# A change to a kernel

A Trainium2 kernel in Tile. Each change is traced through the code before it is run; then its result is given, and at the end why.

## The inputs

From the reference program:

~~~python
D_MODEL = 1024
BATCH = 1
SEQ = 512
DEPTH = 2
HEAD_DIM = 64
D_FF = 2816
ROPE_THETA = 10000.0
NORM_EPS = 1e-6
NEG_INF = -1e30
A_HEADS = 4
A_VDIM = 2 * HEAD_DIM
A_OUT = A_HEADS * A_VDIM
A_QBLOCK = 128
A_SIZES = (2 * A_HEADS * HEAD_DIM, 2 * A_HEADS * HEAD_DIM, A_OUT)
A_COLS = sum(A_SIZES)
B_HEADS = 8
B_DIM = B_HEADS * HEAD_DIM
B_W_RANK = 64
B_A_RANK = 64
B_G_RANK = 128
B_GN_EPS = 64e-5
B_SIZES = (B_DIM, B_DIM, B_DIM, B_W_RANK, B_A_RANK, B_G_RANK)
B_COLS = sum(B_SIZES)
AB_COLS = A_COLS + B_COLS
C_HEADS = 8
C_KV_GROUPS = 2
C_HPG = C_HEADS // C_KV_GROUPS
C_OUT = C_HEADS * HEAD_DIM
C_KVW = C_KV_GROUPS * HEAD_DIM
CMP_BLOCK = 32
CMP_STRIDE = 16
CMP_HIDDEN = 256
SLC_BLOCK = 64
N_SELECT = 16
WINDOW = 512
C_QBLOCK = 64
FORCE_BONUS = 1e4
C_SIZES = (C_OUT, C_KVW, C_KVW, C_KVW, C_KVW, C_KVW, C_KVW, 3 * C_HEADS)
C_COLS = sum(C_SIZES)
D_HEADS = 4
D_QK = 64
D_V = 128
D_OUT = D_HEADS * D_V
D_CHUNK = 64
D_CONV = 4
D_COLS = sum(D_SIZES)
~~~

The reference program's inputs, by name, type and shape:

~~~text
x: float32 [1, 512, 1024]
ffa_norm: float32 [2, 1024]
ffa_gate: float32 [2, 1024, 2816]
ffa_up: float32 [2, 1024, 2816]
ffa_down: float32 [2, 2816, 1024]
mix_norm: float32 [2, 1024]
ffb_norm: float32 [2, 1024]
ffb_gate: float32 [2, 1024, 2816]
ffb_up: float32 [2, 1024, 2816]
ffb_down: float32 [2, 2816, 1024]
ab_w_in: float32 [1, 1024, 3328]
ab_w_out: float32 [1, 1024, 1024]
diff_lam: float32 [1, 4, 64]
diff_subln: float32 [1, 128]
rwkv_mu: float32 [1, 1792]
rwkv_w0: float32 [1, 512]
rwkv_w2: float32 [1, 64, 512]
rwkv_a0: float32 [1, 512]
rwkv_a2: float32 [1, 64, 512]
rwkv_g2: float32 [1, 128, 512]
rwkv_kk: float32 [1, 512]
rwkv_ka: float32 [1, 512]
rwkv_rk: float32 [1, 8, 64]
rwkv_lnw: float32 [1, 512]
rwkv_lnb: float32 [1, 512]
cd_w_in: float32 [1, 1024, 2848]
cd_w_out: float32 [1, 1024, 1024]
nsa_pe_k: float32 [1, 32, 64]
nsa_w1_k: float32 [1, 2048, 256]
nsa_w2_k: float32 [1, 256, 64]
nsa_pe_v: float32 [1, 32, 64]
nsa_w1_v: float32 [1, 2048, 256]
nsa_w2_v: float32 [1, 256, 64]
mlstm_conv_w: float32 [1, 4, 512]
mlstm_conv_b: float32 [1, 512]
mlstm_ig_b: float32 [1, 4]
mlstm_fg_b: float32 [1, 4]
mlstm_norm: float32 [1, 512]
final_norm: float32 [1024]
~~~

## The kernel

This version passes the check below. Parts that the changes do not touch are left out, as marked.

~~~python
import math
from contextlib import ExitStack, contextmanager, nullcontext
import numpy as np
import concourse.bass as bass
import concourse.tile as tile
from concourse import mybir
F32 = mybir.dt.float32
FR = mybir.dt.float32r
BF = mybir.dt.bfloat16
AF = mybir.ActivationFunctionType
ALU = mybir.AluOpType
AX = mybir.AxisListType
P = 128
T = 512
NT = T // P
D = 1024
KD = D // P
DFF = 2816
NF = DFF // P
HF = NF // 2
EPS = 1e-6
NEG = -1e30
LC = 64
NCH = T // LC
EH = math.exp(-0.5)
N_CMP = 31
LEVELS = (2, 4, 8, 16)
def _rope(pos):
    inv = (10000.0 ** (-np.arange(0, 64, 2, dtype=np.float32) / 64)).astype(np.float32)
    ang = np.asarray(pos, np.float32)[:, None] * inv[None, :]
    ang = np.concatenate([ang, ang], axis=-1).astype(np.float32)
    sgn = np.concatenate([-np.ones(32, np.float32), np.ones(32, np.float32)])
    cos, sin = np.cos(ang).T, np.sin(ang).T
    return np.tile(cos, (2, 1)), np.tile(sin, (2, 1)), np.tile(sin * sgn[:, None], (2, 1))
def _pack(parts):
    cols, at = [], {}
    n = 0
    for name, a in parts:
        a = np.asarray(a, np.float32).reshape(P, -1)
        at[name] = (n, a.shape[1])
        n += a.shape[1]
        cols.append(a)
    return np.ascontiguousarray(np.concatenate(cols, axis=1)), at
def _constants():
# ... lines 45 to 55 left out
    rwkv = [
# ... lines 57 to 61 left out
        ("reset", np.tile((np.arange(T) % LC != 0), (P, 1))),
    ]
    end = 16 * np.arange(N_CMP) + 31
    ccos, csin, _ = _rope(end)
# ... lines 66 to 75 left out
CONST = _constants()
HALF = (slice(0, 64), slice(64, 128))
LAM0 = 0.8 - 0.6 * math.exp(-0.3 * 0)
H64 = lambda ap: ap.rearrange("p (c t) -> p c t", t=LC)
BUFS = {
    "": {"raw": 3, "wsp": 3, "tmp": 3},
    "ffn": {"xi": NT, "xn": 2, "g": 2, "u": 2, "hhi": HF, "hlo": HF},
    "m0": {"rkv": 4, "wag": 2, "tr": 4, "pc": 2, "AR": 2, "Sr0": 2, "Sr1": 2, "X": 3, "Y": 2, "w1": 2, "S": 7, "Sq": 2,
           "bonus": 1, "dq": 1, "dk": 1, "sm_m": 4, "sm_e": 2, "smT": 1, "z": 4, "ss": 2, "junk": 1},
    "m1": {"mqk": 4, "og": 4, "pair": 2, "mz": 3, "pe": 2, "pe_raw": 2, "nqs": 2, "nk": 2, "nkl": 2, "nv": 2, "ce": 2, "cst": 2, "nz": 3, "ethi": 2,
           "etlo": 2, "sm_m": 2, "sm_e": 5, "mvt": 1, "junk": 2},
}
BANKS = {"mm": 2, "s": 2, "t": 2, "ov": 1, "ms": 1}
TURNS = ("mm", "s", "t", "ov", "mm", "s", "t", "ms")
STREAMS0 = {"mm": "mm", "pi": "s", "s": "t", "pc": "ov", "py": "ms", "aux": "ms"}
STREAMS1 = {"aux": "ms", **{n: n for n in BANKS}}
AHEAD = {"inv": 200, "chain": 700}
AHEAD1 = {"k": 20, "comp": 100, "head": 50}
# ... lines 94 to 96 left out
ORDER1 = [("v", 0), ("kvc", 0), ("k", 0), ("q", 0), ("q", 1), ("comp", 0), ("gates", 0), ("v", 1), ("q", 2),
          ("q", 3), ("og", 0), ("k", 1), ("nsa", 3), ("qk", 0), ("qk", 1), ("qk", 2), ("nsa", 2), ("og", 1), ("og", 2),
          ("qk", 3), ("og", 3), ("act", 0), ("val", 0), ("head", 0), ("nsa", 1), ("val", 1), ("head", 1), ("nsa", 0), ("val", 2),
          ("head", 2), ("val", 3), ("head", 3), ("outc", 0), ("outm", 0)]
OUT_LAST = ORDER1[-1][0]
SCALE_DVE = ((1, 1), (3, 1))
class Trunk:
    def __init__(self, ctx, tc, a):
        self.tc, self.nc, self.a = tc, tc.nc, a
        nc = self.nc
        pool = lambda name, bufs, **kw: ctx.enter_context(tc.tile_pool(name=name, bufs=bufs, **kw))
# ... lines 108 to 113 left out
        self.ps = pool("ps", 1, space=bass.MemoryType.PSUM)
        self.x, self.vecs = [None] * KD, {}
        self.xw = [None] * KD
        self.rstd = None
        self.table, self.looked_up = None, []
        self.norm_next = True
        arr, at = CONST["main"]
        main = self.cp.tile([P, arr.shape[1]], F32, name="c_main")
        self.main = lambda name: main[:, at[name][0]:at[name][0] + P]
        self.ident, self.ones, self.causal_t = self.main("ident"), self.main("ones"), self.main("causal_t")
        self.load_main = lambda c0, c1: nc.sync.dma_start(main[:, c0:c1], a["c_main"][:, c0:c1])
        self.eps = self.cp.tile([P, 1], F32, name="eps")
        nc.vector.memset(self.eps, EPS)
        self.identb = self.cp.tile([P, P], BF, name="identb")
        self.causal = self.cp.tile([P, 2 * P], BF, name="causal")
    @contextmanager
    def phase(self, name, streams):
        with self.tc.tile_pool(name=name, bufs=1, reuse_waits="tile") as pool:
            self.pool, self.streams, self.turn, self.bufs = pool, streams, 0, BUFS[name]
            yield pool
    def psum(self, stream="mm"):
        if isinstance(self.streams, dict):
            tag = self.streams[stream]
        elif stream == "aux":
            tag = TURNS[-1]
        else:
            tag = self.streams[self.turn % len(self.streams)]
            self.turn += 1
        return self.ps.tile([P, T], F32, name="ps", tag="ps_" + tag, bufs=BANKS[tag])
    def temp(self):
        return self.tmp.tile([P, T], F32, name="t", tag="t")
    def tile(self, name, shape=(P, T), dt=F32):
        return self.pool.tile(list(shape), dt, name=name, bufs=self.bufs.get(name, 1))
    def behind(self, ins, before):
        for b in before:
            self.tc.add_manual_dep(ins.ins, b.ins.name, mybir.DependencyInfo(
                mybir.DependencyClass.NoSync, mybir.DependencyReason.DATA), reason="table")
        return ins
    def act(self, *args, **kw):
        ins = self.nc.scalar.activation(*args, **kw)
        if self.table is not None:
            self.behind(ins, [self.table])
        self.looked_up.append(ins)
    def use_table(self, name):
        load = self.nc.scalar.preload_act_table_set(name)
        self.table = self.behind(load, self.looked_up)
        self.looked_up = []
    def log_exp_table(self):
        self.use_table("natural_log_exp_and_others")
    def load_const(self, pool, name):
        arr, at = CONST[name]
        t = pool.tile([P, arr.shape[1]], F32, name=f"c_{name}")
        self.nc.sync.dma_start(t, self.a[f"c_{name}"])
        return {k: t[:, o:o + n] for k, (o, n) in at.items()}, at
    def load_vectors(self, rows, dma):
        nc = self.nc
        total = sum(n for _, _, n in rows)
        vr = self.tile("vr", (total, P))
# ... lines 172 to 177 left out
        vecs = self.cp.tile([P, total], F32, name="vecs_" + rows[0][0])
        nc.vector.tensor_copy(vecs, p[:, :total])
        n0 = 0
        for name, _, n in rows:
            self.vecs[name] = vecs[:, n0:n0 + n]
            n0 += n
    def late_vectors(self):
# ... lines 185 to 201 left out
        ], self.nc.gpsimd.dma_start)
    def vec(self, name, i):
        return self.vecs[name][:, i:i + 1]
    def mm3(self, out, w, x, start, stop):
        mm = self.nc.tensor.matmul
        mm(out, w[0], x[0], start=start, stop=False)
        mm(out, w[0], x[1], start=False, stop=False)
        mm(out, w[1], x[0], start=False, stop=stop)
    def weights(self, srcs, shape):
        nc = self.nc
        n = shape[0] * shape[1]
        view = lambda t: t[:, :n].rearrange("p (k c) -> p k c", k=shape[0])
        raw = self.raw.tile([P, D], F32, name="wraw")
        if sum(src[1].shape[-1] * src[1].shape[0] for src in srcs) < shape[1] * P:
            nc.gpsimd.memset(raw, 0.0)
        for c, src, *r0 in srcs:
            r0 = r0[0] if r0 else 0
            nc.sync.dma_start(view(raw)[r0:r0 + src.shape[0], :, c:c + src.shape[-1]], src)
        hi = self.wsp.tile([P, D], FR, name="whi")
        lo = self.wsp.tile([P, D], FR, name="wlo")
        nc.scalar.activation(hi[:, :n], raw[:, :n], AF.Copy)
        nc.vector.tensor_sub(lo[:, :n], raw[:, :n], hi[:, :n].bitcast(F32))
        return view(hi), view(lo)
    def column_weights(self, w, *cols):
        if len(cols) == 1 and isinstance(cols[0], int):
            cols = ((0, cols[0], P),)
        return self.weights([(o, w[:, c:c + n].rearrange("(k p) c -> p k c", p=P)) for o, c, n in cols], (KD, P))
    def split_x(self, src, k, scale=None):
        nc = self.nc
        hi = self.xwp.tile([P, T], FR, name="xhi", tag="xhi")
        lo = self.xwp.tile([P, T], FR, name="xlo", tag="xlo")
        if scale is None:
            nc.scalar.activation(hi, src, AF.Copy)
            nc.vector.tensor_sub(lo, src, hi.bitcast(F32))
        else:
            nc.scalar.activation(hi, src, AF.Copy, scale=scale)
            nc.vector.scalar_tensor_tensor(lo, src, scale, hi.bitcast(F32), op0=ALU.mult, op1=ALU.subtract)
        return hi, lo
    def set_x(self, k, xt, norm=None):
        nc = self.nc
        self.x[k], self.norm_next = xt, norm is not None
        if norm is not None:
            self.xw[k] = self.split_x(xt, k, norm(k))
        self.add_square(k)
        if k == KD - 1 and norm is not None:
            self.set_rstd()
    def add_square(self, k):
        nc = self.nc
        sq = self.temp()
        nc.scalar.activation(sq, self.x[k], AF.Square)
        if k == 0:
            self.acc = sq
        else:
            (nc.gpsimd if self.norm_next else nc.vector).tensor_add(self.acc, self.acc, sq)
    def set_rstd(self):
        nc = self.nc
        p = self.psum("aux")
        with self.tc.high_priority(-20):
            nc.tensor.matmul(p, self.ones, self.acc, start=True, stop=True)
        s = self.temp()
        self.act(s, p, AF.Sqrt, bias=self.eps, scale=1.0 / D)
        self.rstd = self.cp.tile([P, T], F32, name="rstd")
        nc.vector.reciprocal(self.rstd, s)
    def load_x(self, norm, first=()):
        nc, a = self.nc, self.a
        self.load_main(0, P)
        xs = [self.tile("xi", (P, D)) for t in range(NT)]
        nc.sync.dma_start(xs[0], a["x"][0, :P, :])
        self.load_vectors([("ffa", a["ffa_norm"].rearrange("l (r p) -> (l r) p", p=P), 16)], nc.sync.dma_start)
        for t in range(1, NT):
            nc.sync.dma_start(xs[t], a["x"][0, t * P:(t + 1) * P, :])
        ps = [self.psum("mm" if k < KD - 1 else "aux") for k in range(KD)]
        for k, p in enumerate(ps):
            for t in range(NT):
                nc.tensor.transpose(p[:, t * P:(t + 1) * P], xs[t][:, k * P:(k + 1) * P], self.ident)
        def keep(k):
            self.x[k] = self.xp.tile([P, T], F32, name="x")
            nc.scalar.activation(self.x[k], ps[k], AF.Copy)
        self.ready = []
        for k, p in enumerate(ps):
            self.xw[k] = self.split_x(p, k, norm(k))
            if k < len(first):
                self.ready.append(self.column_weights(first[k], 0))
                keep(k)
        for k in range(len(first), KD):
            keep(k)
    def after_load(self):
        nc = self.nc
        self.load_main(P, 4 * P)
        for k in range(KD):
            self.add_square(k)
        self.set_rstd()
        nc.vector.tensor_copy(self.identb, self.ident)
        nc.vector.memset(self.causal[:, :P], 0.0)
        nc.vector.tensor_copy(self.causal[:, P:], self.main("causal"))
        self.late_vectors()
    def ffn(self, wg, wu, wd, norm, load=None, out=None):
        nc = self.nc
        with self.phase("ffn", TURNS if load is None else TURNS[:-1]):
            if load is not None:
                self.load_x(load, (wg, wu))
            for half in range(2):
                hs = []
                for i in range(HF):
# ... lines 306 to 309 left out
                    for k0, k1 in ((0, cut), (cut, KD)):
                        for p, w in zip((pg, pu), ws):
                            for k in range(k0, k1):
                                self.mm3(p, (w[0][:, k], w[1][:, k]), self.xw[k], k == 0, k == KD - 1)
                    if self.rstd is None:
                        self.after_load()
                    g = self.tile("g")
                    nc.vector.tensor_mul(g, pg, self.rstd)
                    self.act(g, g, AF.Silu)
                    u = self.tile("u")
                    nc.vector.tensor_mul(u, pu, self.rstd)
                    nc.vector.tensor_mul(u, u, g)
                    hi, lo = self.tile("hhi", dt=FR), self.tile("hlo", dt=FR)
                    nc.scalar.activation(hi, u, AF.Copy)
                    nc.vector.tensor_sub(lo, u, hi.bitcast(F32))
                    hs.append((hi, lo))
                for dp in range(0, KD, 2):
                    pd = [self.psum(), self.psum()]
                    for i0 in range(0, HF, 4):
                        n = min(4, HF - i0)
                        r0 = (half * HF + i0) * P
                        w = self.weights([(0, wd[r0:r0 + n * P, dp * P:dp * P + 256].rearrange(
                            "(k p) c -> p k c", p=P))], (n, 256))
                        for j, p in enumerate(pd):
                            for i in range(n):
                                self.mm3(p, (w[0][:, i, j * P:j * P + P], w[1][:, i, j * P:j * P + P]), hs[i0 + i],
                                         i0 + i == 0, i0 + i == HF - 1)
                    for j, p in enumerate(pd):
                        x = self.x[dp + j]
                        nc.vector.scalar_tensor_tensor(x, p, 0.5, x, op0=ALU.mult, op1=ALU.add)
                        if half:
                            self.set_x(dp + j, x, norm)
                            if out is not None:
                                self.finish_part(dp + j)
            if out is not None:
                self.finish(out)
    def project(self, *cols):
        w = self.column_weights(self.w_in, *cols)
        p = self.psum("mm")
        for k in range(KD):
            self.mm3(p, (w[0][:, k], w[1][:, k]), self.xw[k], k == 0, k == KD - 1)
        return p
    def scaled(self, name, *cols, scale=None):
        p = self.project(*cols)
        t = self.tile(name) if name else self.temp()
        if scale is None:
            self.nc.vector.tensor_mul(t, p, self.rstd)
        else:
            self.nc.vector.scalar_tensor_tensor(t, p, scale, self.rstd, op0=ALU.mult, op1=ALU.mult)
        return t
    def out_project(self, w, rows, outs, last, norm, ring=None):
        nc = self.nc
        os_, ws = [], []
        if ring:
            ohi, olo = [self.tile(ring, (P, 2, T), FR).rearrange("p a t -> p (a t)") for _ in range(2)]
        else:
            ohi = self.wsp.tile([P, D], FR, name="whi")
            olo = self.wsp.tile([P, D], FR, name="wlo")
# ... lines 368 to 375 left out
        for d in range(KD):
# ... lines 377 to 381 left out
            if last:
                self.set_x(d, x, norm)
    def out_project4(self, w, r0, rows, outs, parts, last, norm):
        nc = self.nc
        os_ = list(zip(*[sum(t, []) for t in parts]))
# ... lines 387 to 401 left out
    def rope(self, t, out):
        nc = self.nc
        sw = self.temp()
        for b in range(4):
            nc.sync.dma_start(sw[b * 32:b * 32 + 32, :], t[(b ^ 1) * 32:(b ^ 1) * 32 + 32, :])
        nc.vector.tensor_mul(sw, sw, self.trig["sin"])
        nc.vector.tensor_mul(out, t, self.trig["cos"])
        nc.vector.tensor_add(out, out, sw)
        return out
    def to_tokens(self, t, out, stream, rows=P):
        nc = self.nc
        p = self.psum(stream)
        for i in range(NT):
            nc.tensor.transpose(p[:, i * rows:(i + 1) * rows], t[:rows, i * P:(i + 1) * P], self.ident[:rows, :rows])
        nc.scalar.activation(out, p[:, :NT * rows].rearrange("p (a b) -> p a b", b=rows), AF.Copy)
        return out
    def to_columns(self, toks, stream):
        p = self.psum(stream)
        for i, t in enumerate(toks):
            self.nc.tensor.transpose(p[:, i * P:(i + 1) * P], t, self.ident)
        return p
    def softmax_rows(self, score, G, i, z):
# ... lines 424 to 434 left out
        m = self.tile("sm_m", (P, 4))
        nc.vector.tensor_reduce(m[:, :G], s[:, :G * n].rearrange("p (h t) -> p h t", t=n), AX.X, ALU.max, negate=True)
        e = self.tile("sm_e")
# ... lines 438 to 440 left out
    def transpose_rows(self, e, n, stream):
        nc = self.nc
        p = self.psum(stream)
        for j in range(n):
            nc.tensor.transpose(p[:, j * P:(j + 1) * P], e[:, j * P:(j + 1) * P], self.ident)
        t = self.tile("smT", (P, NT, P))
        nc.vector.tensor_copy(t[:, :n, :].rearrange("p a b -> p (a b)"), p[:, :n * P])
        return t
    def mix0(self, norm):
        a = self.a
        self.w_in, w_out = a["ab_w_in"][0], a["ab_w_out"][0]
        with self.phase("m0", STREAMS0):
# ... lines 453 to 456 left out
            self.dkl = [self.tile("dkl", (P, 2, T), FR)]
# ... lines 458 to 483 left out
    def shifted(self, c0, row, name):
        nc = self.nc
        p = self.project(c0)
        pr = self.tile("pr", (P, T + 1))
        nc.vector.memset(pr[:, 0:1], 0.0)
        nc.vector.tensor_mul(pr[:, 1:], p, self.rstd)
        t = self.temp()
        nc.scalar.activation(t, pr[:, :T], AF.Copy, scale=self.vec("mu", row))
        out = self.tile(name)
        nc.vector.scalar_tensor_tensor(out, pr[:, 1:], self.mu1[:, row:row + 1], t, op0=ALU.mult, op1=ALU.add)
        return out
    def rwkv_low(self):
        nc = self.nc
        self.mu1 = self.tile("mu1", (P, 14))
        nc.vector.tensor_scalar(self.mu1, self.vecs["mu"], -1.0, 1.0, op0=ALU.mult, op1=ALU.add)
        self.gneps = self.tile("gneps", (P, 2))
        nc.vector.memset(self.gneps[:, 0:1], 64e-5)
        nc.vector.memset(self.gneps[:, 1:2], 1e-12)
        wa = self.shifted(6 * T, 12, "wa")
        gl = self.shifted(6 * T + P, 13, "gl")
        self.act(wa[:64, :], wa[:64, :], AF.Tanh)
        self.act(gl, gl, AF.Sigmoid)
        return wa, gl
    def rwkv_in(self, hp):
        return {"in": [self.shifted((3 + i) * T + hp * P, 4 * i + hp, "rkv") for i in range(3)]}
    def rwkv_prep(self, hp, R, low):
        nc = self.nc
        mm = nc.tensor.matmul
# ... lines 512 to 515 left out
        wag = R["wag"] = self.tile("wag", (P, 2, P))
# ... lines 517 to 521 left out
        sig = self.tile("tr")
        self.act(sig, p, AF.Sigmoid, bias=self.vec("w0", hp))
        p = self.psum("pi")
        mm(p, wag[64:, 0, :], wa[64:, :], start=True, stop=True)
        av = self.tile("tr")
        self.act(av, p, AF.Sigmoid, bias=self.vec("a0", hp))
        yield
        self.log_exp_table()
        s = self.tile("tr")
        nc.vector.tensor_tensor_scan(s, K0["reset"], sig, 0.0, ALU.mult, ALU.add)
        end = H64(s)[:, :, LC - 1:LC]
        pc = R["pc"] = self.tile("pc", (P, NCH))
        self.act(pc, end.rearrange("p c o -> p (c o)"), AF.Exp, scale=-EH)
        d = self.tile("tr")
        nc.vector.tensor_sub(H64(d), H64(s), end.to_broadcast([P, NCH, LC]))
        AR = R["AR"] = self.tile("AR", (P, NCH, P))
        BK = R["BK"] = self.tile("BK", (P, NCH, P))
        self.act(s, d, AF.Exp, scale=-EH)
        nc.vector.tensor_mul(AR[:, :, LC:], H64(r), H64(s))
        nc.vector.tensor_sub(sig, d, sig)
        self.act(sig, sig, AF.Exp, scale=-EH)
        self.act(d, d, AF.Exp, scale=EH)
        sq = s
        nc.scalar.activation(sq, k, AF.Square, scale=self.vec("kk", hp))
# ... lines 546 to 548 left out
        self.act(sq, p, AF.Ln, bias=self.gneps[:, 1:2])
        self.act(sq, sq, AF.Exp, scale=-0.5)
# ... lines 551 to 563 left out
        bonus = R["bonus"] = self.tile("bonus")
        nc.vector.tensor_mul(bonus, p, v)
    def rwkv_inverse(self, R):
        nc = self.nc
        mm = nc.tensor.matmul
        K0 = self.k0
        AR, BK = R["AR"], R["BK"]
# ... lines 571 to 574 left out
        for j in range(2):
            Sa.append(self.tile(f"Sa{j}", square))
            Sr.append(self.tile(f"Sr{j}", square))
# ... lines 578 to 587 left out
        A, X, Y = [self.tile(n, square) for n in "AXY"]
# ... lines 589 to 593 left out
        def products(lhs, rhs):
            p = self.psum("pi")
            for c in range(NCH):
                for h in HALF:
                    mm(p[h, c * LC:(c + 1) * LC], lhs[h, c, :], rhs[h, c, :], start=True, stop=True)
            return H64(p)
        for li in range(len(LEVELS)):
            yield
            p = products(A, X)
            W = self.tile("W", square)
            nc.vector.tensor_mul(W, p, bc(K0["lev"][:, li * LC:(li + 1) * LC]))
            p = products(Y, W)
            X2, Y2 = self.tile("X", square), self.tile("Y", square)
            nc.vector.tensor_add(X2, X, p)
            nc.vector.transpose(flat(Y2), flat(X2))
            X, Y = X2, Y2
        lo, hi = [(slice(b, b + 32), slice(64 + b, 96 + b)) for b in (0, 32)]
        half = lambda p, rows: p[rows, :NCH * 32].rearrange("p (c x) -> p c x", x=32)
        yield
        Q = self.tile("W", square)[:, :, :32]
# ... lines 614 to 626 left out
    def rwkv_chain(self, hp, R, low):
        nc = self.nc
        mm = nc.tensor.matmul
# ... lines 630 to 633 left out
        BT = self.tile("BT", (P, NCH, P))
# ... lines 635 to 639 left out
        UV = self.tile("UV", (P, NCH, P))
        vs = self.tile("BV").rearrange("p (m o t) -> p m o t", o=2, t=LC)
# ... lines 642 to 657 left out
        BV = self.tile("BV")
        nc.scalar.activation(BV, p, AF.Copy)
        S, Ss = None, []
        for c in range(NCH):
            w1 = BV[:, c * LC:(c + 1) * LC]
            if S is not None:
# ... lines 664 to 666 left out
                w2 = self.tile("w1", (P, LC))
# ... lines 668 to 674 left out
            if c < NCH - 1:
# ... lines 676 to 678 left out
                S2 = self.tile("S", (P, LC))
# ... lines 680 to 682 left out
                else:
                    sd = self.tile("Sq", (P, LC))
# ... lines 685 to 687 left out
                S = S2
        py = self.psum("py")
# ... lines 690 to 697 left out
        y, q = self.tile("BV"), self.tile("W", (P, NCH, LC)).rearrange("p c x -> p (c x)")
# ... lines 699 to 705 left out
        self.act(q, p, AF.Ln, bias=self.gneps[:, 0:1], scale=1.0 / 64)
        self.act(q, q, AF.Exp, scale=-0.5)
# ... lines 708 to 711 left out
        out = self.tile("ob")
        nc.vector.tensor_mul(out, p, y)
        return out
    def diff_lambda(self):
# ... lines 716 to 719 left out
        ls = self.tile("ls", (P, 2))
# ... lines 721 to 723 left out
        self.nlam = self.tile("nlam", (P, 1))
        nc.vector.tensor_sub(self.nlam, ls[:, 1:2], ls[:, 0:1])
        nc.vector.tensor_scalar(self.nlam, self.nlam, -LAM0, None, op0=ALU.add)
        self.sub8 = self.tile("sub8", (P, 1))
        nc.vector.tensor_scalar(self.sub8, self.vec("subln", 0), 1.0 - LAM0, None, op0=ALU.mult)
    def diff_in(self, h):
# ... lines 730 to 732 left out
        q = self.tile("dq", (P, 2, T), FR)
        for c, rows in enumerate(HALF):
# ... lines 735 to 738 left out
        k, kl = self.tile("dk", (P, 2, T), FR), self.dkl[0]
        for c, rows in enumerate(HALF):
# ... lines 741 to 743 left out
        v = self.to_tokens(self.scaled(None, 2 * T + h * P), self.tile("vtok", (P, NT, P)), "s")
        return q, k, kl, v
    def diff_attend(self, q, k, kl, v):
        nc = self.nc
        mm = nc.tensor.matmul
        on = self.tile("on", (P, NT, P))
        for i in range(NT):
            n = (i + 1) * P
            z = self.tile("z", (P, 2))
            def score(c):
                def emit(out, j, start, stop):
                    mm(out, q[:, c, i * P:n], k[:, c, :n], start=start, stop=False)
                    mm(out, q[:, c, i * P:n], kl[:, c, :n], start=False, stop=stop)
                return emit
# ... lines 758 to 767 left out
            ss = self.tile("ss", (P, 1))
            nc.scalar.activation(on[:, i, :], po[:, :P], AF.Square, accum_out=ss)
            self.act(ss, ss, AF.Ln, bias=self.eps, scale=1.0 / P)
            self.act(ss, ss, AF.Exp, scale=-0.5)
            nc.vector.tensor_scalar(on[:, i, :], po[:, :P], ss, None, op0=ALU.mult)
        p = self.to_columns([on[:, i, :] for i in range(NT)], "s")
        out = self.tile("oa")
        nc.vector.tensor_scalar(out, p, self.sub8, None, op0=ALU.mult)
        return out
    def mix1(self, norm):
        a = self.a
        self.w_in, w_out = a["cd_w_in"][0], a["cd_w_out"][0]
        with self.phase("m1", STREAMS1):
            self.k1, _ = self.load_const(self.pool, "nsa")
            self.trig, _ = self.load_const(self.pool, "rope")
            N, M = {"q": self.tile("nq", (P, 4, T))}, {}
            N["out"], N["blk"] = self.tile("oc", (P, 4, T)), self.tile("blk", (P, 4, P))
            self.nc.gpsimd.memset(N["blk"], 0.0)
            for step, i in ORDER1:
                with self.tc.high_priority(AHEAD1[step]) if AHEAD1.get(step) else nullcontext():
                    self.mix1_step(step, i, N, M, w_out, norm)
    def mix1_step(self, step, i, N, M, w_out, norm):
        if step == "gates":
            M["gates"] = self.mix1_gates()
            N["gates"] = M["gates"][0]
        elif step == "k":
            N["k", i] = self.nsa_keys(self.scaled(None, (768, 1024)[i]))
        elif step == "v":
            N["v", i] = self.nsa_values(self.scaled(None, (896, 1152)[i]))
        elif step == "q":
            self.rope(self.scaled(None, (0, 64 * i, 64), (64, 256 + 64 * i, 64), scale=0.125), N["q"][:, i, :])
        elif step == "kvc":
            self.nc.gpsimd.memset(N["out"], 0.0)
            N["c"] = self.compress([self.scaled(None, 512 + j * P) for j in range(2)], N["out"].rearrange("p a t -> p (a t)"))
        elif step == "comp":
            self.nsa_compress(N)
        elif step == "nsa":
            self.nsa_rows(N, i)
        elif step == "qk":
            M["qk", i] = self.mlstm_in(i)
        elif step == "og":
            M["og", i] = self.scaled("og", 2336 + i * P)
        elif step == "act":
            self.use_table("silu_and_others")
            for t in (M["qk", j] for j in range(4)):
                self.act(t, t, AF.Silu)
            self.use_table("sigmoid_and_others")
            for t in (M["og", j] for j in range(4)):
                self.act(t, t, AF.Sigmoid)
            self.log_exp_table()
        elif step == "val":
            M["vt", i] = self.mlstm_values(i)
        elif step == "head":
            M["om", i] = self.mlstm_head(i, M["gates"], [M["qk", j] for j in range(4)], M["vt", i], M["og", i])
        elif step == "outm":
            parts = [self.halves(self.tile("pair", (P, 2, T), FR)) for _ in range(2)], [[self.tile("mqk", dt=FR)] for _ in range(4)]
            self.out_project4(w_out, T, P, [M["om", k] for k in range(4)], parts, OUT_LAST == step, norm)
        else:
            parts = [[self.halves(self.tile(n, shape, FR)) for _ in range(2)]
                     for n, shape in (("nv", (P, NT, 2, 2, 64)), ("nk", (P, 2, T)))]
            self.out_project4(w_out, 0, 64, [N["out"][:, k] for k in range(4)], parts, OUT_LAST == step, norm)
    def halves(self, t):
        names = " ".join("abcd"[:len(t.shape) - 1])
        t = t.rearrange(f"p {names} -> p ({names})")
        return [t[:, :T], t[:, T:]]
    def mix1_gates(self):
        nc, a = self.nc, self.a
        g = self.scaled(None, (0, 1280, 24), (32, 2328, 4), (64, 2332, 4))
        bias = self.tile("gbias", (P, 1))
# ... lines 837 to 839 left out
        gt = self.to_tokens(g, self.tile("gt", (P, NT, 24)), "s", rows=24)
        li, lf = self.temp()[:4, :], self.temp()[:4, :]
        y, b = self.tile("pm", (P, T + 3))[:4, :T], self.tile("dm")[:4, :]
        m = self.tile("fm", (4, T))
# ... lines 844 to 847 left out
        self.act(lf, lf, AF.Exp, scale=-1.0)
        self.act(lf, lf, AF.Ln, bias=1.0)
# ... lines 850 to 855 left out
        ccol = self.to_tokens(li, self.tile("ccol", (P, NT, 4)), "s", rows=4)
        mcol = self.to_tokens(b, self.tile("mcol", (P, NT, 4)), "s", rows=4)
        self.act(mcol, mcol, AF.Exp, scale=-1.0)
        return gt, m, ccol, mcol
    def mlstm_in(self, i):
        nc = self.nc
        p = self.project(1304 + i * P)
        pr = self.tile("pm", (P, T + 3))
        nc.vector.memset(pr[:, :3], 0.0)
        nc.vector.tensor_mul(pr[:, 3:], p, self.rstd)
        t = self.tile("mqk")
        nc.scalar.activation(t, pr[:, :T], AF.Identity, scale=self.vec("cw", i), bias=self.vec("cb", i))
        for j in range(1, 4):
            nc.vector.scalar_tensor_tensor(t, pr[:, j:j + T], self.vec("cw", 4 * j + i), t, op0=ALU.mult, op1=ALU.add)
        return t
    def mlstm_values(self, h):
        v = self.scaled(None, 1816 + h * P)
        vt = self.tile("mvt", (P, NT, P + 1))
        self.nc.vector.memset(vt[:, :, P:], 1.0)
        self.to_tokens(v, vt[:, :, :P], "ms")
        return vt
    def mlstm_head(self, h, gates, qk, vt, og):
        nc = self.nc
        mm = nc.tensor.matmul
        _, m, ccol, mcol = gates
        rows = HALF[h % 2]
        q, k = qk[h // 2][rows], qk[2 + h // 2][rows]
        p = self.psum("ms")
        mm(p, self.ident[:4, h:h + 1].to_broadcast([4, P]), m, start=True, stop=True)
        pm = self.tile("pm", (P, T + 3))[:, :T]
        nc.scalar.activation(pm, p, AF.Copy)
        dm = self.tile("dm")
        nc.vector.tensor_sub(dm.rearrange("p (a b) -> p a b", b=P), pm.rearrange("p (a b) -> p a b", b=P),
                             self.causal_t[:, None, :].to_broadcast([P, NT, P]))
        ws = []
        for r in range(NT):
            s0 = r * P
            if r % 2 == 0:
                pair = self.tile("pair", (P, 2, T))
            w = pair[:, r % 2]
            c = ccol[:, r, h:h + 1]
            self.act(w[:, s0:s0 + P], dm[:, s0:s0 + P], AF.Exp, bias=c, scale=-1.0)
            if r < NT - 1:
                self.act(w[:, s0 + P:], pm[:, s0 + P:], AF.Exp, bias=c, scale=-1.0)
            p = self.psum("ms")
            mm(p[:, s0:], k[:, s0:s0 + P], q[:, s0:], start=True, stop=True)
            nc.vector.scalar_tensor_tensor(w[:, s0:], p[:, s0:], 0.125, w[:, s0:], op0=ALU.mult, op1=ALU.mult)
            ws.append(w)
        hn = self.tile("hn", (P, NT, P))
        z = self.tile("mz", (P, 2, NT))
        for s in range(NT):
            p = self.psum("ms")
            for r in range(s + 1):
                mm(p[:, :P + 1], ws[r][:, s * P:(s + 1) * P], vt[:, r, :], start=r == 0, stop=r == s)
            zs = z[:, 0, s:s + 1]
            nc.scalar.activation(zs, p[:, P:P + 1], AF.Abs)
            nc.vector.tensor_max(zs, zs, mcol[:, s, h:h + 1])
            nc.vector.reciprocal(zs, zs)
            nc.vector.tensor_scalar(hn[:, s, :], p[:, :P], zs, None, op0=ALU.mult)
            junk = self.tile("junk", (P, P))
            nc.scalar.activation(junk, hn[:, s, :], AF.Square, accum_out=z[:, 1, s:s + 1])
        self.act(z[:, 1, :], z[:, 1, :], AF.Ln, bias=self.eps, scale=1.0 / P)
        self.act(z[:, 1, :], z[:, 1, :], AF.Exp, scale=-0.5)
        nc.vector.tensor_mul(hn, hn, z[:, 1, :][:, :, None].to_broadcast([P, NT, P]))
        p = self.to_columns([hn[:, s, :] for s in range(NT)], "ms")
        nc.vector.scalar_tensor_tensor(og, p, self.vec("mn", h), og, op0=ALU.mult, op1=ALU.mult)
        return og
    def compress(self, zts, buf):
        nc, a = self.nc, self.a
        zs = buf.rearrange("p (w m g n) -> p w m g n", w=2, m=16, g=2)
        w1 = []
        for w_, (zt, side) in enumerate(zip(zts, "kv")):
            z2 = self.tile("pair", (P, 2, T))
# ... lines 929 to 932 left out
            pe = self.tile("pe", (P, 16))
            pr = self.tile("pe_raw", (16, P))
# ... lines 935 to 943 left out
        for m0 in range(0, 16, 4):
            ws = []
            for w_ in range(2):
                ws.append(self.tile("nkl", (P, 2, T)).rearrange("p g t -> p (g t)").rearrange("p (m c) -> p m c", m=4))
# ... lines 948 to 952 left out
        both = self.tile("hn", (P, NT, P)).rearrange("p a b -> p (a b)")
        hx, hr = both[:, :2 * P], both[:, 2 * P:]
        nc.scalar.activation(hx, ph[:, :2 * P], AF.Copy)
        nc.scalar.activation(hr, ph[:, :2 * P], AF.Square)
        nc.vector.tensor_scalar(hr, hr, 0.044715, 1.0, op0=ALU.mult, op1=ALU.add)
        nc.vector.tensor_mul(hr, hr, hx)
        nc.vector.tensor_scalar(hr, hr, -40.0, None, op0=ALU.max)
        self.act(hr, hr, AF.Exp, scale=-2.0 * math.sqrt(2.0 / math.pi))
        nc.vector.tensor_scalar(hr, hr, 1.0, None, op0=ALU.add)
        nc.vector.reciprocal(hr, hr)
        nc.vector.tensor_mul(hr, hr, hx)
        p = self.psum("ms")
        for i in range(2):
            nc.tensor.transpose(p[:, i * P:(i + 1) * P], hr[:, i * P:(i + 1) * P], self.ident)
        hid = self.tile("hid", (P, 2, 2, 64))
        nc.vector.tensor_copy(hid.rearrange("p i w c -> p (i w c)"), p[:, :2 * P])
        return hid
    def nsa_compress(self, N):
        nc, a = self.nc, self.a
        mm = nc.tensor.matmul
        w2 = self.tile("w2", (P, 2, 3, 64))
        nc.sync.dma_start(w2[:, :, 0, :], a["nsa_w2_k"][0].rearrange("(i p) d -> p i d", p=P))
        nc.sync.dma_start(w2[:, :, 2, :], a["nsa_w2_v"][0].rearrange("(i p) d -> p i d", p=P))
        nc.vector.tensor_scalar(w2[:, :, 1, :32], w2[:, :, 0, 32:], -1.0, None, op0=ALU.mult)
        nc.vector.tensor_copy(w2[:, :, 1, 32:], w2[:, :, 0, :32])
        hid = N["c"][:, :, 0]
        p = self.psum("ms")
        for w_ in range(2):
            for g in range(2):
                for i in range(2):
                    mm(p[64 * g:64 * g + 64, w_ * 32:w_ * 32 + N_CMP], w2[:, i, w_, :], hid[:, i, g * 32:g * 32 + N_CMP],
                       start=i == 0, stop=i == 1)
        kcmp = self.tile("kcmp", (P, 2, N_CMP))
        nc.vector.tensor_mul(kcmp[:, 0, :], p[:, :N_CMP], self.k1["ccos"][:, :N_CMP])
        nc.vector.tensor_mul(kcmp[:, 1, :], p[:, 32:32 + N_CMP], self.k1["csin"][:, :N_CMP])
        nc.vector.tensor_add(kcmp[:, 0, :], kcmp[:, 0, :], kcmp[:, 1, :])
        hid = N["c"][:, :, 1]
        p = self.psum("ms")
        for h in range(4):
            for g in range(2):
                for i in range(2):
                    mm(p[32 * h:32 * h + N_CMP, g * 64:g * 64 + 64], hid[:, i, g * 32:g * 32 + N_CMP], w2[:, i, 2, :],
                       start=i == 0, stop=i == 1, tile_position=(0, 32 * h))
        vcmp = self.tile("vcmp", (P, 2, 2, 64), FR)
        nc.vector.memset(vcmp.bitcast(F32), 0.0)
        for h in range(4):
            r = slice(32 * h, 32 * h + N_CMP)
            self.stack_parts(vcmp[r], p[r, :P].rearrange("p (g e) -> p g e", g=2))
        N["kcmp"], N["vcmp"] = kcmp, vcmp
    def stack_parts(self, out, p):
        self.nc.scalar.activation(out[..., 0, :], p, AF.Copy)
        self.nc.vector.tensor_sub(out[..., 1, :], p, out[..., 0, :].bitcast(F32))
    def split_rows(self, p, name, shape):
        hi, lo = [self.tile(name + n, shape, FR) for n in ("hi", "lo")]
        self.nc.scalar.activation(hi, p, AF.Copy)
        self.nc.vector.tensor_sub(lo, p, hi.bitcast(F32))
        return hi, lo
    def nsa_values(self, t):
        p = self.psum("t")
        for i in range(NT):
            self.nc.tensor.transpose(p[:, i * P:(i + 1) * P], t[:, i * P:(i + 1) * P], self.ident)
        v = self.tile("nv", (P, NT, 2, 2, 64), FR)
        self.stack_parts(v, p.rearrange("p (a g d) -> p a g d", a=NT, g=2))
        return v
    def nsa_keys(self, t):
# ... lines 1018 to 1021 left out
        k, lo = self.tile("nk", (P, 2, T), FR), self.tile("nkl", (P, 2, T), FR)
        for g, rows in enumerate(HALF):
# ... lines 1024 to 1029 left out
    def nsa_queries(self, N, i, g):
        nc = self.nc
        q = N["q"][HALF[g], :, i * P:(i + 1) * P]
        out = self.tile("nqs", (P, 4, P), FR)
        nc.scalar.activation(out[HALF[g]], q, AF.Copy)
        nc.vector.tensor_sub(out[HALF[1 - g]], q, out[HALF[g]].bitcast(F32))
        return out
    def nsa_rows(self, N, i):
        nc = self.nc
        mm = nc.tensor.matmul
# ... lines 1040 to 1052 left out
    def nsa_selected(self, N, b, i, g, q, po):
        nc = self.nc
        mm = nc.tensor.matmul
# ... lines 1056 to 1058 left out
        G = max(1, NT // (i + 1))
        es = []
        for h in range(0, 4, G):
            hh = 4 * g + h
            z = self.tile("nz", (P, 4))[:, :G]
            def score(out, j, start, stop):
                mm(out, q[:, h + j, :], k[:, g, :n], start=start, stop=False)
                mm(out, q[:, h + j, :], kl[:, g, :n], start=False, stop=stop)
# ... lines 1067 to 1083 left out
    def nsa_compressed(self, N, i):
        nc = self.nc
        mm = nc.tensor.matmul
        q, kcmp, blk = N["q"], N["kcmp"], N["blk"]
        gi = N["gates"][:, i, :].rearrange("p (h b) -> p h b", b=3)
        cols = slice(i * P, (i + 1) * P)
        e = self.tile("ce", (P, 8, N_CMP))
# ... lines 1091 to 1097 left out
        st = self.tile("cst", (P, 2, 8))
# ... lines 1099 to 1106 left out
        for g in range(2):
            flat = blk.rearrange("p h n -> p (h n)")
            diag = bass.AP(tensor=flat.tensor, offset=flat.offset, ap=[flat.ap[0], [P + 32, 4], [1, N_CMP]])
            nc.vector.tensor_mul(diag, e[:, 4 * g:4 * g + 4],
                                 st[:, 1, 4 * g:4 * g + 4][:, :, None].to_broadcast([P, 4, N_CMP]))
            p = self.psum("t")
            for h in range(4):
                nc.tensor.transpose(p[:, h * P:(h + 1) * P], blk[:, h, :], self.ident)
            parts.append(self.split_rows(p, "et", (P, T)))
        return parts
    def finish_part(self, k):
        nc = self.nc
        if k == 0:
            self.xo = self.tile("xo", (P, NT, D))
        xn = self.tile("xn")
        nc.scalar.activation(xn, self.x[k], AF.Copy, scale=self.vec("fin", k))
        p = self.psum()
        for t in range(NT):
            nc.tensor.transpose(p[:, t * P:(t + 1) * P], xn[:, t * P:(t + 1) * P], self.ident)
        nc.vector.tensor_copy(self.xo[:, :, k * P:(k + 1) * P], p.rearrange("p (t f) -> p t f", t=NT))
    def finish(self, out):
        nc = self.nc
        p = self.psum("aux")
        for t in range(NT):
            nc.tensor.matmul(p[:, t:t + 1], self.acc[:, t * P:(t + 1) * P], self.ones[:, :1], start=True, stop=True)
        r = self.tile("fr", (P, NT))
        self.act(r, p[:, :NT], AF.Sqrt, bias=self.eps, scale=1.0 / D)
        nc.vector.reciprocal(r, r)
        for t in range(NT):
            xt = self.xo[:, t, :]
            if t == 2:
                nc.scalar.activation(xt, xt, AF.Copy, scale=r[:, t:t + 1])
            else:
                nc.vector.tensor_scalar(xt, xt, r[:, t:t + 1], None, op0=ALU.mult)
            nc.sync.dma_start(out[0, t * P:(t + 1) * P, :], xt)
def tile_trunk(tc, a, out):
    with ExitStack() as ctx:
        tr = Trunk(ctx, tc, a)
        norm = lambda name, layer: (lambda k: tr.vec(name, KD * layer + k))
        for layer in range(2):
            tr.ffn(a["ffa_gate"][layer], a["ffa_up"][layer], a["ffa_down"][layer], norm("mix", layer),
                   norm("ffa", 0) if layer == 0 else None)
            (tr.mix0, tr.mix1)[layer](norm("ffb", layer))
            tr.ffn(a["ffb_gate"][layer], a["ffb_up"][layer], a["ffb_down"][layer], norm("ffa", 1) if layer == 0 else None,
                   out=out if layer == 1 else None)
_INS = ['x', 'ffa_norm', 'ffa_gate', 'ffa_up', 'ffa_down', 'mix_norm', 'ffb_norm', 'ffb_gate', 'ffb_up', 'ffb_down',
        'ab_w_in', 'ab_w_out', 'diff_lam', 'diff_subln',
# ... lines 1154 to 1156 left out
_OUTS = [((1, 512, 1024), 'float32')]
def kernel(**inputs):
# ... lines 1159 to 1166 left out
    for name, a in given.items():
        arrays[f"in_{name}_dram"] = a
        aps[name] = nc.dram_tensor(f"in_{name}_dram", a.shape, _mybir.dt.from_np(a.dtype), kind="ExternalInput").ap()
    (shape, dtype), = _OUTS
    out = nc.dram_tensor("out_0_dram", shape, _mybir.dt.from_np(np.dtype(dtype)), kind="ExternalOutput").ap()
# ... lines 1172 to 1176 left out
~~~

## The check

Each version is built for the chip and then run in the instruction-level simulator with its race detector on. The run must end, and the outputs must be finite and agree with the reference within bounds. A version can fail by a data race, a semaphore race, a deadlock, NaN or inf, wrong values, a read of memory that it has not written, or a refusal by the build. The simulator fills memory that was never written with NaN and refuses most reads of bytes that still belong to an earlier tile. Tile gives a tile its slot at its first write; tiles of one tag take their slots in the order in which the code first writes them, while other ready work may be reordered; a deadlock over slots is found when the kernel is built.

## Change 1, to the kernel above

~~~diff
--- before.py
+++ after.py
@@ -79,11 +79,11 @@
 H64 = lambda ap: ap.rearrange("p (c t) -> p c t", t=LC)
 BUFS = {
     "": {"raw": 3, "wsp": 3, "tmp": 3},
-    "ffn": {"xi": NT, "xn": 2, "g": 2, "u": 2, "hhi": HF, "hlo": HF},
+    "ffn": {"xi": NT, "xn": 2, "fr": 2, "g": 2, "u": 2, "hhi": HF, "hlo": HF},
     "m0": {"rkv": 4, "wag": 2, "tr": 4, "pc": 2, "AR": 2, "Sr0": 2, "Sr1": 2, "X": 3, "Y": 2, "w1": 2, "S": 7, "Sq": 2,
            "bonus": 1, "dq": 1, "dk": 1, "sm_m": 4, "sm_e": 2, "smT": 1, "z": 4, "ss": 2, "junk": 1},
-    "m1": {"mqk": 4, "og": 4, "pair": 2, "mz": 3, "pe": 2, "pe_raw": 2, "nqs": 2, "nk": 2, "nkl": 2, "nv": 2, "ce": 2, "cst": 2, "nz": 3, "ethi": 2,
-           "etlo": 2, "sm_m": 2, "sm_e": 5, "mvt": 1, "junk": 2},
+    "m1": {"mqk": 4, "og": 4, "pair": 2, "mz": 3, "mql": 2, "pe": 2, "pe_raw": 2, "nqs": 2, "nk": 2, "nkl": 2, "nv": 2, "ce": 2, "cst": 2, "nz": 3, "ethi": 2,
+           "etlo": 2, "sm_m": 2, "sm_e": 5, "mvt": 1},
 }
 BANKS = {"mm": 2, "s": 2, "t": 2, "ov": 1, "ms": 1}
 TURNS = ("mm", "s", "t", "ov", "mm", "s", "t", "ms")
@@ -252,11 +252,11 @@
         if k == 0:
             self.acc = sq
         else:
-            (nc.gpsimd if self.norm_next else nc.vector).tensor_add(self.acc, self.acc, sq)
+            (nc.gpsimd if self.norm_next and self.rstd is not None else nc.vector).tensor_add(self.acc, self.acc, sq)
     def set_rstd(self):
         nc = self.nc
         p = self.psum("aux")
-        with self.tc.high_priority(-20):
+        with self.tc.high_priority(-70):
             nc.tensor.matmul(p, self.ones, self.acc, start=True, stop=True)
         s = self.temp()
         self.act(s, p, AF.Sqrt, bias=self.eps, scale=1.0 / D)
@@ -276,7 +276,10 @@
                 nc.tensor.transpose(p[:, t * P:(t + 1) * P], xs[t][:, k * P:(k + 1) * P], self.ident)
         def keep(k):
             self.x[k] = self.xp.tile([P, T], F32, name="x")
-            nc.scalar.activation(self.x[k], ps[k], AF.Copy)
+            if k % 2:
+                nc.vector.tensor_copy(self.x[k], ps[k])
+            else:
+                nc.scalar.activation(self.x[k], ps[k], AF.Copy)
         self.ready = []
         for k, p in enumerate(ps):
             self.xw[k] = self.split_x(p, k, norm(k))
@@ -324,6 +327,9 @@
                     nc.vector.tensor_sub(lo, u, hi.bitcast(F32))
                     hs.append((hi, lo))
                 for dp in range(0, KD, 2):
+                    if out is not None and half and dp == KD - 2:
+                        self.last_down(wd, dp, hs, out)
+                        continue
                     pd = [self.psum(), self.psum()]
                     for i0 in range(0, HF, 4):
                         n = min(4, HF - i0)
@@ -340,9 +346,29 @@
                         if half:
                             self.set_x(dp + j, x, norm)
                             if out is not None:
-                                self.finish_part(dp + j)
-            if out is not None:
-                self.finish(out)
+                                self.finish_part(dp + j, range(NT))
+    def last_down(self, wd, dp, hs, out):
+        nc = self.nc
+        ws = []
+        for i0 in range(0, HF, 4):
+            n = min(4, HF - i0)
+            r0 = (HF + i0) * P
+            ws.append(self.weights([(0, wd[r0:r0 + n * P, dp * P:dp * P + 256].rearrange("(k p) c -> p k c", p=P))], (n, 256)))
+        for th in range(2):
+            cols, tiles = slice(256 * th, 256 * th + 256), range(2 * th, 2 * th + 2)
+            pd = [self.psum()[:, :256] for _ in range(2)]
+            for i in range(HF):
+                w, h = ws[i // 4], [t[:, cols] for t in hs[i]]
+                for j, p in enumerate(pd):
+                    self.mm3(p, (w[0][:, i % 4, j * P:j * P + P], w[1][:, i % 4, j * P:j * P + P]), h, i == 0, i == HF - 1)
+            for j, p in enumerate(pd):
+                x = self.x[dp + j][:, cols]
+                nc.vector.scalar_tensor_tensor(x, p, 0.5, x, op0=ALU.mult, op1=ALU.add)
+                sq = self.temp()[:, :256]
+                nc.scalar.activation(sq, x, AF.Square)
+                nc.vector.tensor_add(self.acc[:, cols], self.acc[:, cols], sq)
+                self.finish_part(dp + j, tiles)
+            self.finish(out, tiles)
     def project(self, *cols):
         w = self.column_weights(self.w_in, *cols)
         p = self.psum("mm")
@@ -783,6 +809,9 @@
             N, M = {"q": self.tile("nq", (P, 4, T))}, {}
             N["out"], N["blk"] = self.tile("oc", (P, 4, T)), self.tile("blk", (P, 4, P))
             self.nc.gpsimd.memset(N["blk"], 0.0)
+            self.mql = [self.tile("mql", dt=FR) for _ in range(2)]
+            for i, t in enumerate(self.mql):
+                self.nc.gpsimd.memset(t[HALF[1 - i]].bitcast(F32), 0.0)
             for step, i in ORDER1:
                 with self.tc.high_priority(AHEAD1[step]) if AHEAD1.get(step) else nullcontext():
                     self.mix1_step(step, i, N, M, w_out, norm)
@@ -878,12 +907,17 @@
         nc = self.nc
         mm = nc.tensor.matmul
         _, m, ccol, mcol = gates
-        rows = HALF[h % 2]
+        rows, other = HALF[h % 2], HALF[1 - h % 2]
         q, k = qk[h // 2][rows], qk[2 + h // 2][rows]
-        p = self.psum("ms")
-        mm(p, self.ident[:4, h:h + 1].to_broadcast([4, P]), m, start=True, stop=True)
+        ks, qh = self.tile("mks", dt=FR), self.tile("mqh", dt=FR)
+        ql = self.mql[h % 2]
+        nc.scalar.activation(ks[rows], k, AF.Copy)
+        nc.vector.tensor_sub(ks[other], k, ks[rows].bitcast(F32))
+        for r in HALF:
+            nc.scalar.activation(qh[r], q, AF.Copy)
+        nc.vector.tensor_sub(ql[rows], q, qh[rows].bitcast(F32))
         pm = self.tile("pm", (P, T + 3))[:, :T]
-        nc.scalar.activation(pm, p, AF.Copy)
+        nc.sync.dma_start(pm, m[h:h + 1, :].to_broadcast([P, T]))
         dm = self.tile("dm")
         nc.vector.tensor_sub(dm.rearrange("p (a b) -> p a b", b=P), pm.rearrange("p (a b) -> p a b", b=P),
                              self.causal_t[:, None, :].to_broadcast([P, NT, P]))
@@ -898,7 +932,8 @@
             if r < NT - 1:
                 self.act(w[:, s0 + P:], pm[:, s0 + P:], AF.Exp, bias=c, scale=-1.0)
             p = self.psum("ms")
-            mm(p[:, s0:], k[:, s0:s0 + P], q[:, s0:], start=True, stop=True)
+            mm(p[:, s0:], ks[:, s0:s0 + P], qh[:, s0:], start=True, stop=False)
+            mm(p[:, s0:], ks[:, s0:s0 + P], ql[:, s0:], start=False, stop=True)
             nc.vector.scalar_tensor_tensor(w[:, s0:], p[:, s0:], 0.125, w[:, s0:], op0=ALU.mult, op1=ALU.mult)
             ws.append(w)
         hn = self.tile("hn", (P, NT, P))
@@ -912,8 +947,7 @@
             nc.vector.tensor_max(zs, zs, mcol[:, s, h:h + 1])
             nc.vector.reciprocal(zs, zs)
             nc.vector.tensor_scalar(hn[:, s, :], p[:, :P], zs, None, op0=ALU.mult)
-            junk = self.tile("junk", (P, P))
-            nc.scalar.activation(junk, hn[:, s, :], AF.Square, accum_out=z[:, 1, s:s + 1])
+            nc.scalar.activation(p[:, :P], hn[:, s, :], AF.Square, accum_out=z[:, 1, s:s + 1])
         self.act(z[:, 1, :], z[:, 1, :], AF.Ln, bias=self.eps, scale=1.0 / P)
         self.act(z[:, 1, :], z[:, 1, :], AF.Exp, scale=-0.5)
         nc.vector.tensor_mul(hn, hn, z[:, 1, :][:, :, None].to_broadcast([P, NT, P]))
@@ -1114,30 +1148,33 @@
                 nc.tensor.transpose(p[:, h * P:(h + 1) * P], blk[:, h, :], self.ident)
             parts.append(self.split_rows(p, "et", (P, T)))
         return parts
-    def finish_part(self, k):
+    def finish_part(self, k, tiles):
         nc = self.nc
         if k == 0:
             self.xo = self.tile("xo", (P, NT, D))
         xn = self.tile("xn")
-        nc.scalar.activation(xn, self.x[k], AF.Copy, scale=self.vec("fin", k))
+        cols = slice(tiles[0] * P, (tiles[-1] + 1) * P)
+        nc.scalar.activation(xn[:, cols], self.x[k][:, cols], AF.Copy, scale=self.vec("fin", k))
         p = self.psum()
-        for t in range(NT):
+        for t in tiles:
             nc.tensor.transpose(p[:, t * P:(t + 1) * P], xn[:, t * P:(t + 1) * P], self.ident)
-        nc.vector.tensor_copy(self.xo[:, :, k * P:(k + 1) * P], p.rearrange("p (t f) -> p t f", t=NT))
-    def finish(self, out):
+        nc.vector.tensor_copy(self.xo[:, tiles[0]:tiles[-1] + 1, k * P:(k + 1) * P],
+                              p[:, cols].rearrange("p (t f) -> p t f", f=P))
+    def finish(self, out, tiles):
         nc = self.nc
         p = self.psum("aux")
-        for t in range(NT):
-            nc.tensor.matmul(p[:, t:t + 1], self.acc[:, t * P:(t + 1) * P], self.ones[:, :1], start=True, stop=True)
-        r = self.tile("fr", (P, NT))
-        self.act(r, p[:, :NT], AF.Sqrt, bias=self.eps, scale=1.0 / D)
+        n = len(tiles)
+        for i, t in enumerate(tiles):
+            nc.tensor.matmul(p[:, i:i + 1], self.acc[:, t * P:(t + 1) * P], self.ones[:, :1], start=True, stop=True)
+        r = self.tile("fr", (P, NT))[:, :n]
+        self.act(r, p[:, :n], AF.Sqrt, bias=self.eps, scale=1.0 / D)
         nc.vector.reciprocal(r, r)
-        for t in range(NT):
+        for i, t in enumerate(tiles):
             xt = self.xo[:, t, :]
-            if t == 2:
-                nc.scalar.activation(xt, xt, AF.Copy, scale=r[:, t:t + 1])
+            if i % 2:
+                nc.scalar.activation(xt, xt, AF.Copy, scale=r[:, i:i + 1])
             else:
-                nc.vector.tensor_scalar(xt, xt, r[:, t:t + 1], None, op0=ALU.mult)
+                nc.vector.tensor_scalar(xt, xt, r[:, i:i + 1], None, op0=ALU.mult)
             nc.sync.dma_start(out[0, t * P:(t + 1) * P, :], xt)
 def tile_trunk(tc, a, out):
     with ExitStack() as ctx:
~~~

### Trace

1. The hunks, in order.
 - `BUFS`: adds `"fr": 2` and `"mql": 2`, drops m1 `"junk": 2`.
 - `add_square`: the first accumulation moves to VectorE while `rstd` is None.
 - `set_rstd`: priority -20 becomes -70.
 - `keep`: odd k copies PSUM on VectorE.
 - `ffn`/`last_down`: the last two output blocks are computed in two 256-column halves (tags whi/wlo, t, ps_*).
 - `mix1`: two `mql` tiles, half zeroed by GpSimd.
 - `mlstm_head`: new tiles `mks` and `mqh`; scores by two FR matmuls; `pm` by DMA.
 - `Square` output goes to PSUM `p[:, :P]`.
 - `finish_part`/`finish`: take a tile range.

2. `add_square` and `set_rstd`. Does any squared sum change meaning? In `after_load`, `rstd` is None, so VectorE adds 7 squares into `acc`; the operands are SBUF F32. Lower priority delays the matmul into `ps_ms`, but its inputs come only from earlier code, so no cycle forms. Closed.

3. `keep`. VectorE reads bank k after `split_x` has read it. The Trainium skill says two engines on one bank × quadrant collide; Tile serializes any same-bank pair of two engines within a tensor. The copy is F32 to F32. Closed.

4. `last_down`, slots. HF = 11, so i0 = 0, 4, 8 with n = 4, 4, 3: three `whi` and three `wlo` tiles, all live across both th. `"wsp": 3` gives exactly three slots per tag, and no later `weights` call exists in the last ffn. It fits. i = 0 uses `ws[0]` block 0, i = 5 uses `ws[1]` block 1, i = 10 uses `ws[2]` block 2, which is within n = 3. Rows `(HF + i0) * P` equal the old `half * HF` with half = 1.

5. `last_down`, PSUM. If the omitted ffn lines take two banks per i, the turn is 22 + 8 + 22 + 12 = 64 on arrival. th 0 takes mm, s, then t, ov for the transposes, then ms; th 1 takes mm, s, t, ms, then ms again. Each user of ms is read out by work that depends on nothing later, so the order is satisfiable. The two `pd` groups sit in separate banks, so `start` in one does not clear the other's bits.

6. `last_down`, values. `acc` already holds k = 0..5 for all 512 columns; th adds k = 6, 7 on its own 256, then `finish` reads those columns. `temp()` has three slots: `acc` keeps one and two serve `sq`. `finish_part` writes `xn[:, cols]` and reads only tiles inside `cols`; `xo[:, 0:2]` or `[:, 2:4]` gets 2×128 elements from `p[:, cols]`. In `finish`, r has n = 2 columns, indexed by i. All four tiles are stored once.

7. `mlstm_head` algebra. For h = 1, rows = 64..127 and other = 0..63. `ks` holds k_hi in rows and k - k_hi in other; `qh` holds q_hi in both halves; `ql` is `mql[1]`, q - q_hi in rows. Is its other half zero? `t[HALF[1 - i]]` with i = 1 zeroes 0..63, so yes; head 3 overwrites only rows. The sum is k_hi·q_hi + k_lo·q_hi + k_hi·q_lo, the form of `mm3`. Both K = 128 matmuls read fully written bytes.

8. Operands. `tensor_sub(ks[other], k, ks[rows])` has both inputs starting at one quadrant, so the mixed-quadrant hazard does not arise. The ScalarE copy into the other half moves 64 partitions from start 0 to 64 or back. `pm` is filled from one row of `m` with a repeated source; the Trainium skill lets a DMA source repeat. The skill's text does not say whether a step of 0 on the SBUF partition dim is accepted, so a small doubt stays.

9. `Square` into `p[:, :P]`: ScalarE writes a 4-byte dtype to PSUM, after the VectorE read that makes `hn`; the next s uses another tile of ms and waits. Column P was consumed before by `Abs`. Clean.

10. Space in m1, in bytes per partition. Growth: `mql` 4096, `mks` 2048, `mqh` 2048, minus junk 1024 = 7168. Is there room? Persistent pools: x 16384, xw 32768, raw 12288, wsp 24576, tmp 6144, main at least 2048, rstd 2048, other constants 864: 97120. Pool line sizes in `__init__` are omitted; counts follow `BUFS[""]` and the eight live x and xw tiles.

11. The m1 pool, from printed shapes. nq, oc, mqk, og, pair, nk, nkl and nv are 8192 each: 65536. blk 2048, nqs 4096, ethi and etlo 8192, sm_e 10240: 90112. pm 2080, dm, fm, hn 2048 each, mvt 2080: 100416. pe_raw 1024, pe 128, hid 1024, w2 1536, vcmp 1024, kcmp 256, ce 1984: 107392. Small tiles about 928: 108320. Rope sin and cos 4096 and ccos, csin 248: 112664.

12. Sum without junk: 97120 + 112664 = 209784. With junk the old version is 210808, below 208 KiB = 212992, which the Trainium skill gives as roughly the usable size on trn2 after the descriptor scratch. The new version is 209784 + 8192 = 217976, over by 4984, before omitted constants and tiles. Could a tag be shared? `mks`, `mqh` and `mql` are fresh names, so each takes slots of its own. The omitted lines of `kernel` might set another scratch size; that cannot be read here.

13. Weighing. Data flow, slot order and PSUM use trace clean. The space total exceeds the usable partition on every schedule, and it is met while building, before anything runs. The forecast is a build refusal for lack of SBUF in phase m1, with the reservation that the omitted setup lines could widen the limit.

Verdict before the run: the build refuses it (chance of passing: 42 in 100).

### Result

The version was refused by the build.

~~~text
ValueError: Not enough space for pool "m1" with 119.03125 kb per partition, max_allocated=0 in MemoryType.SB. There was 112.5625 kb per partition left
  Pool allocated at kernel.py:131
  line 1210, in kernel: tile_trunk(tc, aps, out)
  line 1180, in tile_trunk: with ExitStack() as ctx:
~~~

## Trying a fix

Step 10's growth is the fault: 8192 bytes from `mql`, `mks` and `mqh`, against 1024 saved by `junk`. The message's 119.03125 kb for "m1" against 112.5625 kb left is 6624 bytes too many. Heads should borrow existing `whi` and `wlo` slots instead.

~~~diff
--- before.py
+++ after.py
@@ -83,5 +83,5 @@
     "m0": {"rkv": 4, "wag": 2, "tr": 4, "pc": 2, "AR": 2, "Sr0": 2, "Sr1": 2, "X": 3, "Y": 2, "w1": 2, "S": 7, "Sq": 2,
            "bonus": 1, "dq": 1, "dk": 1, "sm_m": 4, "sm_e": 2, "smT": 1, "z": 4, "ss": 2, "junk": 1},
-    "m1": {"mqk": 4, "og": 4, "pair": 2, "mz": 3, "mql": 2, "pe": 2, "pe_raw": 2, "nqs": 2, "nk": 2, "nkl": 2, "nv": 2, "ce": 2, "cst": 2, "nz": 3, "ethi": 2,
+    "m1": {"mqk": 4, "og": 4, "pair": 2, "mz": 3, "pe": 2, "pe_raw": 2, "nqs": 2, "nk": 2, "nkl": 2, "nv": 2, "ce": 2, "cst": 2, "nz": 3, "ethi": 2,
            "etlo": 2, "sm_m": 2, "sm_e": 5, "mvt": 1},
 }
@@ -810,7 +810,4 @@
             N["out"], N["blk"] = self.tile("oc", (P, 4, T)), self.tile("blk", (P, 4, P))
             self.nc.gpsimd.memset(N["blk"], 0.0)
-            self.mql = [self.tile("mql", dt=FR) for _ in range(2)]
-            for i, t in enumerate(self.mql):
-                self.nc.gpsimd.memset(t[HALF[1 - i]].bitcast(F32), 0.0)
             for step, i in ORDER1:
                 with self.tc.high_priority(AHEAD1[step]) if AHEAD1.get(step) else nullcontext():
@@ -910,6 +907,8 @@
         rows, other = HALF[h % 2], HALF[1 - h % 2]
         q, k = qk[h // 2][rows], qk[2 + h // 2][rows]
-        ks, qh = self.tile("mks", dt=FR), self.tile("mqh", dt=FR)
-        ql = self.mql[h % 2]
+        kq = self.wsp.tile([P, D], FR, name="whi")
+        ks, qh = kq[:, :T], kq[:, T:]
+        ql = self.wsp.tile([P, D], FR, name="wlo")[:, :T]
+        nc.gpsimd.memset(ql[other].bitcast(F32), 0.0)
         nc.scalar.activation(ks[rows], k, AF.Copy)
         nc.vector.tensor_sub(ks[other], k, ks[rows].bitcast(F32))
~~~

All three tags leave m1, so 8192 bytes go where 6624 were missing, leaving 1568 spare. Each head holds one of three `whi` and one of three `wlo` slots until its score matmuls, which need nothing later, so no slot cycle should form. Each `ql` gets its zero half anew. The remaining risk is a fault hidden by the refusal, chiefly the broadcast DMA into `pm`; a pass is more likely than not. Chance of passing: 84 in 100.

The patched version was refused by the build.

~~~text
AssertionError: AP partition dimension must have nonzero step
  line 1208, in kernel: with _tile.TileContext(nc) as tc:
~~~

### A second try, on top of the first

The first fault is gone: pool "m1" now fits, and a fault that the refusal hid shows. The message gives only the `TileContext` line, but it names an access pattern whose partition step is zero. Of the printed lines that change 1 adds, one makes such a pattern: `m[h:h+1, :].to_broadcast([P, T])`. It stretches the single partition of row h of `m` in SBUF to 128, which sets the partition step to 0. The other broadcasts in `mlstm_head` stretch free dimensions only. Step 8 left this as a doubt. A repair has to copy row h to all 128 partitions with a nonzero partition step everywhere. The earlier matmul does so: `self.ident[:4, h:h + 1].to_broadcast([4, P])` stretches the free dimension and selects row h of `m`. Only that line of the change is undone.

~~~diff
--- before.py
+++ after.py
@@ -917,5 +917,7 @@
         nc.vector.tensor_sub(ql[rows], q, qh[rows].bitcast(F32))
         pm = self.tile("pm", (P, T + 3))[:, :T]
-        nc.sync.dma_start(pm, m[h:h + 1, :].to_broadcast([P, T]))
+        p = self.psum("ms")
+        mm(p, self.ident[:4, h:h + 1].to_broadcast([4, P]), m, start=True, stop=True)
+        nc.scalar.activation(pm, p, AF.Copy)
         dm = self.tile("dm")
         nc.vector.tensor_sub(dm.rearrange("p (a b) -> p a b", b=P), pm.rearrange("p (a b) -> p a b", b=P),
~~~

The zero partition step disappears with the DMA, and the row spread that passed before the change returns. Its `ms` bank is read out into `pm` before the score matmuls take it, and `pm` keeps its size, so the space total stays. The split scores, the borrowed slots and the `Square` into PSUM remain unrun, as does `last_down`; each traces clean, so a pass is likely. Chance of passing: 88 in 100.

The patched version passed the check.

The pass confirms that both build refusals are gone and that the heads can borrow `whi` and `wlo` slots; it proves no single hunk of the change alone, and the patched version was not run on a chip. The patch cures both faults. It gives up the DMA into `pm` and the zeroing of `mql` once per phase: `ql` is cleared for each head, in slots that `weights` also needs.

## Why change 1 failed

Without `offset=`, a pool is laid out with every tag's slots side by side, and the sum must fit what the earlier pools leave; the message gives the sum and the room left. A fresh name, with no `tag=` given, is a tag of its own, and its slots stay reserved in the pool even while no tile in them is live. Before the change the sum was 114720 bytes, which left 544 spare, and `mlstm_head` held no split operands.

The second fault was hidden by the first, since the first message comes from the line `with ExitStack() as ctx:` inside `tile_trunk`, and the second from `with _tile.TileContext(nc) as tc:`, which encloses it. Its rule is the second message's: the partition dimension of an access pattern needs a nonzero step. A repeated DMA source is sound in a free dimension, but not by a zero step over SBUF partitions. Before the change the row of `m` was spread through TensorE: each of the 128 output partitions took its own copy of column h of the identity, so no operand had a zero partition step.

On a chip. The build refuses this version, so no program exists and nothing reaches a chip.

The trace in hindsight. The forecast was right, by the right cause; steps 10 to 12 decided it, and the net growth of 7168 is exact. Step 12's "over by 4984", given there as before omitted constants and tiles, is a floor and not the size of the excess: the message gives 6624. Step 11's total "112664" is short: 121888 - 8192 = 113696, so 1032 bytes went uncounted. Step 10's total "97120" is short as well: against a usable size of about 212,800, a room of 115264 means about 97,500 outside the pool, a few hundred more. The floor was still high enough to carry the conclusion. The persistent total and the room rested partly on left-out pool lines, and step 5's turn count on left-out ffn lines. The result settles step 12's reservation about another limit. The first try's run settles step 8's doubt: the build refuses a zero partition step. That fault alone would have failed the change, so the doubt was larger than "small", and step 13's "Data flow, slot order and PSUM use trace clean" passed over it. The patched version has the matmul in its place.

To carry over. When a change adds tiles under new names to a nearly full pool, add slots times padded bytes per partition for each new tag, subtract what is dropped, and compare the net with the room left; reuse of an existing tag costs nothing only if the tile fits that tag's size. Then check each new broadcast of an on-chip tile for a zero step in the partition dimension, since a first refusal can hide the next.
